# A change to a kernel

A Trainium2 kernel in raw Bass. Each change is traced through the code before it is run; then its result is given, and at the end why.

## The inputs

From the reference program:

~~~python
D_MODEL = 2048
BATCH = 1
SEQ = 256
DEPTH = 2
DEC_BATCH = 8
DEC_SEQ = 8
PAST_LEN = 2048
PAGE_SIZE = 128
M_HEADS = 8
M_DQK = D_MODEL // (2 * M_HEADS)
M_DV = D_MODEL // M_HEADS
M_CHUNK = 64
GATE_CAP = 15.0
H_DK = 128
H_HEADS = D_MODEL // H_DK
H_DV = D_MODEL // H_HEADS
H_FDIM = H_HEADS * H_DK
H_CHUNK = 32
FF_DIM = -(-8 * D_MODEL // (3 * 256)) * 256
N_MLSTM = (DEPTH + 1) // 2
N_HGRN = DEPTH // 2
M_IN = 2 * M_HEADS * M_DQK + 2 * M_HEADS * M_DV + 2 * M_HEADS
H_IN = 2 * H_FDIM + 2 * H_HEADS * H_DV
EPS = 1e-6
kernel_name = 'hybrid_mlstm_hgrn2_step'
_drawn_inputs = setup_inputs
def setup_inputs(seed: int = 0) -> dict:
    key = jax.random.key(seed)
    ks = jax.random.split(key, 24)
    nrm = jax.random.normal
    f32 = jnp.float32
    return {
        'x_prompt': nrm(ks[0], (BATCH, SEQ, D_MODEL), f32),
        'x_sample': nrm(ks[1], (DEC_BATCH, DEC_SEQ, D_MODEL), f32),
        'state_mlstm_C': 0.5 * nrm(ks[2], (N_MLSTM, DEC_BATCH, M_HEADS, M_DQK, M_DV), f32),
        'state_mlstm_n': jnp.abs(nrm(ks[3], (N_MLSTM, DEC_BATCH, M_HEADS, M_DQK), f32)),
        'state_mlstm_m': nrm(ks[4], (N_MLSTM, DEC_BATCH, M_HEADS), f32),
        'state_hgrn_S': 0.5 * nrm(ks[5], (N_HGRN, DEC_BATCH, H_HEADS, H_DK, H_DV), f32),
        'norm_mix_g': 1.0 + 0.02 * nrm(ks[6], (DEPTH, D_MODEL), f32),
        'norm_ffn_g': 1.0 + 0.02 * nrm(ks[7], (DEPTH, D_MODEL), f32),
        'norm_final_g': 1.0 + 0.02 * nrm(ks[8], (D_MODEL,), f32),
        'mlstm_w_in': nrm(ks[9], (N_MLSTM, D_MODEL, M_IN), f32) * D_MODEL ** -0.5,
        'mlstm_b_gates': jnp.concatenate([0.1 * nrm(ks[10], (N_MLSTM, M_HEADS), f32),
                                          3.0 + 3.0 * jax.random.uniform(ks[11], (N_MLSTM, M_HEADS), f32)], axis=-1),
        'mlstm_head_norm_g': 1.0 + 0.02 * nrm(ks[12], (N_MLSTM, M_HEADS * M_DV), f32),
        'mlstm_w_out': nrm(ks[13], (N_MLSTM, M_HEADS * M_DV, D_MODEL), f32) * (M_HEADS * M_DV) ** -0.5,
        'hgrn_w_in': nrm(ks[14], (N_HGRN, D_MODEL, H_IN), f32) * D_MODEL ** -0.5,
        'hgrn_lower_bounds': 0.1 * nrm(ks[15], (DEPTH, H_FDIM), f32),
        'hgrn_g_norm_g': 1.0 + 0.02 * nrm(ks[16], (N_HGRN, H_HEADS * H_DV), f32),
        'hgrn_w_out': nrm(ks[17], (N_HGRN, H_HEADS * H_DV, D_MODEL), f32) * (H_HEADS * H_DV) ** -0.5,
        'ffn_w_up': nrm(ks[18], (DEPTH, D_MODEL, 2 * FF_DIM), f32) * D_MODEL ** -0.5,
        'ffn_w_down': nrm(ks[19], (DEPTH, FF_DIM, D_MODEL), f32) * FF_DIM ** -0.5,
    }
def setup_inputs(seed=0):
    import zlib
    import numpy as np
    out = dict(_drawn_inputs(seed))
    spreads = {}
    factors = {'norm_final_g': 8.181,
     'mlstm_head_norm_g': 3.888,
     'hgrn_g_norm_g': 21.439,
     'norm_ffn_g': 2.93}
    for name, (base, spread) in spreads.items():
        noise = np.random.default_rng([zlib.crc32(name.encode()), seed]).standard_normal(out[name].shape)
        drawn = base * np.exp(spread * noise) if base else spread * noise
        out[name] = __import__('jax').numpy.asarray(drawn.astype(out[name].dtype))
    for name, factor in factors.items():
        out[name] = (out[name] * factor).astype(out[name].dtype)
    return out
~~~

## The kernel

This version passes the check below. Parts that the changes do not touch are left out, as marked.

~~~python
from contextlib import ExitStack
import concourse.bass as bass
from concourse import mybir
P = 128
D = 2048
KT = D // P
TP = 256
NB, TB = 8, 8
TS = NB * TB
T = TP + TS
ROW_GROUPS = 4
TW = T + TS
MH, MDV = 8, 256
# ... lines 14 to 21 left out
FAR = 1e30
# ... lines 23 to 28 left out
class Phase:
    def __init__(self, name, base, iters, per, k, ring, raw_before, weights, rows, columns, banks=2):
        self.name, self.base, self.iters, self.per, self.k = name, base, iters, per, k
        self.ring, self.raw_before, self.weights, self.rows, self.columns = ring, raw_before, weights, rows, columns
# ... lines 33 to 45 left out
class FirstTiles(Phase):
    ORDER = (0, 1, 2, 3, 4, 5, (0, 1), (2, 3), 6, 7)
    def __init__(self, name, base, raw_before, weights):
        super().__init__(name, base, 1, len(self.ORDER), KT, 3, raw_before, weights, weights.rearrange("(k p) m -> p k m", p=P), None)
    def small(self, s):
        return isinstance(self.ORDER[s], tuple)
# ... lines 52 to 63 left out
def plan(w_m_in, w_m_out, w_h_in, w_h_out, w_up, w_down):
    phases, raw = [], [0, 0, 0, 0]
    def add(name, iters, per, k, weights, row0, columns, ring=4, banks=2):
        rows = weights.rearrange("(k p) m -> p k m", p=P)[:, row0:row0 + k, :]
        base = phases[-1].end if phases else 0
        phases.append(Phase(name, base, iters, per, k, ring, list(raw), weights, rows, columns, banks))
        for slot in range(ring):
            raw[slot] += iters * per // ring
    def project(name, weights):
        base = phases[-1].end
        phases.append(FirstTiles(name + "_first", base, list(raw), weights))
        for s in range(phases[-1].per):
            raw[phases[-1].slot(s)] += 1
        add(name, 2, 4, KT, weights, 0, [((8 + s) * P, 4 * P) for s in range(4)])
        phases[-1].first_tile = 8
    def ffn(layer):
        for g, (first, n) in enumerate(GROUPS):
# ... lines 81 to 83 left out
    q, k, v, o = 0, MH * P, 2 * MH * P, 2 * MH * P + MH * MDV
    add("m_in", MH, 6, KT, w_m_in, 0,
        [(k, P), (v, MDV), (v + P, MDV), (q, P), (o, MDV), (o + P, MDV)], ring=3)
# ... lines 87 to 92 left out
def need(engine, semaphore, value):
    if not isinstance(value, int) or value > 0:
        engine.wait_ge(semaphore, value)
def trunk(nc, x_prompt, x_sample, C_in, n_in, m_in, S_in, norm_mix_g, norm_ffn_g, norm_final_g,
# ... lines 97 to 102 left out
    with ExitStack() as ctx:
        ctx.enter_context(nc.allow_non_contiguous_dma(reason="64 stabilisers and 16 biases, one word each"))
        def sb(name, shape, dt=F32):
            return ctx.enter_context(nc.sbuf_tensor(name, shape, dt))
        def sem(name):
            return ctx.enter_context(nc.semaphore(name))
# ... lines 109 to 112 left out
        g_lo = sb("g_lo", [P, KT, T], F32R)
# ... lines 114 to 117 left out
        ones = sb("ones", [P, P])
        tree_mask = sb("tree_mask", [P, len(LEVELS), 3 * 32], I8)
        own_group = sb("own_group", [P, ROW_GROUPS, 32], I8)
        seq_mask = sb("seq_mask", [P, NB])
        half_mask = sb("half_mask", [P, 2])
# ... lines 123 to 129 left out
        eps_col = sb("eps_col", [P, 1])
        n_cols = sb("n_cols", [P, NB, MH])
        n_new = sb("n_new", [P, (NB + 1) * MH])
        gate_cols = sb("gate_cols", [P, 3, 3, MH])
        spread = sb("spread", [P, NB + TS])
        gate_bias = sb("gate_bias", [40, 2])
        m0 = sb("m0", [MH, NB])
# ... lines 137 to 142 stand in the diff
                self.at = at
            def __call__(self, *shape, parts=P):
                n = 1
                for d in shape:
                    n *= d
                assert self.at + n <= ARENA, (self.at, n)
                v = arena[0:parts, self.at:self.at + n]
                self.at += n
# ... lines 151 to 153 left out
        def group(g):
            return slice(32 * g, 32 * g + 32)
# ... lines 156 to 161 left out
        def packed(v):
            return v.rearrange("p (g w) -> p g w", g=4)
# ... lines 164 to 168 left out
        NROWS = T + NB + TS + TW
        R_DECAY, R_INTER, R_EM = T, T + NB, T + NB + TS
        top = Carve(ARENA - (TP + P + TS))
        penal = top(TP + P + TS)
        n_stage = penal[0:(NB + 1) * MH, 0:P]
        rows_main = g_hi[:, KT - 2:, :].rearrange("p a t -> p (a t)")[:, 0:R_EM]
        head_rows = g_lo[:, KT - 2, 0:P]
        carve = Carve()
        x_tok = carve(3, D)
        vec_rows = carve(P, parts=7 * KT)
        bound_rows = carve(P, parts=2 * KT)
        n_rows = carve(P, parts=TS)
# ... lines 181 to 185 left out
        sq_diag = square.rearrange("p a t -> p (a t)")[:, 0:TP + TS]
        tree = carve(len(LEVELS), P)
        row_pick, wg = carve(40), carve(KT, 2 * MH)
        assert carve.at <= ARENA - (TP + P + TS)
        gate_parts = sumsq
        carve = Carve()
        carve.at = 2 * TW + 2 * TW + 2 * T
        z_gate, t_gate, row_b = carve(T), carve(T), carve(T)
# ... lines 194 to 214 stand in the diff
        q_far = carve(SEG)
        at_q1 = carve.at - SEG - T + P
        q_across = arena[:, at_q1:at_q1 + 2 * (T - P)].rearrange("p (a s) -> p a s", a=2)[:, :, 0:SEG]
        hk, k0, hi_T = (carve(TW) for _ in range(3))
        k_exp = h_logf
        at_pairs = carve.at
        pairs = [carve(level_width(l)) for l in LEVELS]
# ... lines 222 to 228 left out
        S = carve(NB, P)
# ... lines 230 to 235 left out
        assert after_levels.at <= at_pairs + sum(level_width(l) for l in LEVELS)
        carve = Carve()
        fa, f_sig, f_full = carve(2, T), carve(2, T), carve(2, T)
        fu = carve(T)
        carve = Carve()
        y_tok = carve(3, D)
        y_T = carve(2, T)
        y_end = carve.at
        assert y_end <= ARENA - (TP + P + TS)
        bank = [ctx.enter_context(nc.psum_tensor(f"bank{i}", [P, 512], F32)) for i in range(8)]
        MX = bank[2:8]
# ... lines 247 to 251 left out
        squares_out = [v[:, 7:14, :].rearrange("p a t -> p (a t)")[:, half * D // 2:(half + 1) * D // 2]
                       for v in (g_hi, g_lo) for half in range(2)]
# ... lines 254 to 256 left out
        NEW_C, NEW_S = (0, 2, 3, 5), (0, 1, 2, 3)
        raw_landed = [sem(f"raw_landed{i}") for i in range(4)]
        passed = sem("passed")
        hi_done, lo_done = sem("hi_done"), sem("lo_done")
        gemm_done, evac_done = sem("gemm_done"), sem("evac_done")
        X_PARTS = ((0, 2), (2, 6), (6, 11), (11, KT))
        x_landed = [sem(f"x_landed{i}") for i in range(len(X_PARTS))]
        mix_landed, gains_landed, vectors_landed, wg_landed = (sem(n + "_landed") for n in ("mix", "gains", "vectors", "wg"))
        ones_ready, consts_ready, masks_ready = sem("ones_ready"), sem("consts_ready"), sem("masks_ready")
        x_turned, cols_turned, cols_kept = sem("x_turned"), sem("cols_turned"), sem("cols_kept")
        zeros_ready, wg_ready = sem("zeros_ready"), sem("wg_ready")
        x_kept_dve, x_kept_act = sem("x_kept_dve"), sem("x_kept_act")
        lb_diff, lb_exp = sem("lb_diff"), sem("lb_exp")
        gate_parts_done, gate_parts_kept, gates_done = sem("gate_parts_done"), sem("gate_parts_kept"), sem("gates_done")
        rows_hi, rows_ready = sem("rows_hi"), sem("rows_ready")
        gates_scaled, gates_capped, gates_summed, gates_exp = sem("gates_scaled"), sem("gates_capped"), sem("gates_summed"), sem("gates_exp")
        sq_cols_ready, sq_diag_ready = sem("sq_cols_ready"), sem("sq_diag_ready")
        rows_turned, rows_kept, m_stored = sem("rows_turned"), sem("rows_kept"), sem("m_stored")
        x_done, x_hi_done, x_sq_done, x_lo_done = sem("x_done"), sem("x_hi_done"), sem("x_sq_done"), sem("x_lo_done")
        sumsq_ready, sum_done, rstd_ready = sem("sumsq_ready"), sem("sum_done"), sem("rstd_ready")
        m_row, m_turned, m_kept, m_expo, m_weights = sem("m_row"), sem("m_turned"), sem("m_kept"), sem("m_expo"), sem("m_weights")
        m_den, m_ratio, m_oturned = sem("m_den"), sem("m_ratio"), sem("m_oturned")
# ... lines 279 to 285 stand in the diff
        g_gsig, g_scaled = sem("g_gsig"), sem("g_scaled")
        g_fsig, g_f, g_logf = sem("g_fsig"), sem("g_f"), sem("g_logf")
        g_sums, g_exps = sem("g_sums"), sem("g_exps")
        g_diff, g_pairexp = [sem(f"g_diff{i}") for i in range(3)], [sem(f"g_pairexp{i}") for i in range(3)]
        g_pair, g_keys, g_turned, g_levels = sem("g_pair"), sem("g_keys"), sem("g_turned"), sem("g_levels")
        g_ikept, g_kkept, g_ihalf, g_o, g_rstd, g_oturned = (sem("g_" + n) for n in ("ikept", "kkept", "ihalf", "o", "rstd", "oturned"))
        g_Sp = sem("g_Sp")
        g_S, g_full, g_hi_done, g_gated = sem("g_S"), sem("g_full"), sem("g_hi_done"), sem("g_gated")
        S_landed, S_stored = sem("S_landed"), sem("S_stored")
        f_a, f_sig_done, f_hidden = sem("f_a"), sem("f_sig_done"), sem("f_hidden")
        y_gained, y_turned, y_kept = sem("y_gained"), sem("y_turned"), sem("y_kept")
        y_scaled_dve, y_scaled_act, y_stored = sem("y_scaled_dve"), sem("y_scaled_act"), sem("y_stored")
# ... lines 298 to 304 left out
        def load_tile(sp, ph, it, s):
            n = ph.base + it * ph.per + s
            base, step = ph.columns[s]
            column = base + it * step if isinstance(it, int) else sp.snap(base + it * step)
            freed = n - 3 + 1
            need(sp, lo_done, 2 * freed if isinstance(it, int) else sp.snap(2 * freed))
            if not isinstance(it, int):
# ... lines 312 to 314 left out
        def half_of(ph, s, half):
            return slice(half * ph.blocks(s) * P // 2, (half + 1) * ph.blocks(s) * P // 2)
# ... lines 317 to 327 left out
        def split_low(dve, ph, it, s, parts=(0, 1)):
            n = ph.base + it * ph.per + s
            for half in parts:
                part = half_of(ph, s, half)
                dve.wait_ge(hi_done, 2 * n + half + 1)
                dve.tensor_tensor(split_into(w_lo, h_lo, ph, s)[:, part], raw[:, ph.slot(s), part],
                                  split_into(w_hi, h_hi, ph, s)[:, part].bitcast(F32), ALU.subtract).then_inc(lo_done, 1)
# ... lines 335 to 345 left out
        def small_tile(pe, ph, s, outs):
            pe.wait_ge(lo_done, 2 * (ph.base + s + 1))
            for t, out in enumerate(outs):
                for i in range(2):
                    c = slice((2 * i + t) * P, (2 * i + t + 1) * P)
# ... lines 351 to 353 left out
                    pe.matmul(out, tile_hi, g_lo[:, k, :], start=False, stop=False)
# ... lines 355 to 373 left out
        def x_tile_dve(dve, r, j, parity, first):
            if NORM_GAIN[r] is not None:
                dve.wait_ge(x_hi_done, r * KT + j + 1)
                dve.scalar_tensor_tensor(h_lo[:, bass.ds(j, 1), :], x[:, bass.ds(j, 1), :],
                                         gains[:, bass.ds(NORM_GAIN[r] + j, 1)],
                                         h_hi[:, bass.ds(j, 1), :].bitcast(F32),
                                         ALU.mult, ALU.subtract).then_inc(x_lo_done, 1)
# ... lines 381 to 391 left out
        def norm_pe(pe, r):
            pe.wait_ge(sumsq_ready, (r + 1) * KT)
            pe.matmul(MX[5][:, 0:T], ones[:, :], sumsq, start=True, stop=True).then_inc(sum_done, 1)
# ... lines 395 to 442 left out
        def _(pool):
# ... lines 444 to 447 left out
            pool.affine_select(out=ident[:, :], in_=ones[:, :], pattern=[[-1, P]], compare_op=ALU.is_equal,
                               fill=0.0, base=0, channel_multiplier=1).then_inc(ones_ready, 1)
# ... lines 450 to 462 left out
            pool.affine_select(out=penal[:, 0:TP], in_=penal[:, 0:TP], pattern=[[1, TP]], compare_op=ALU.is_ge,
                               fill=FAR, base=0, channel_multiplier=-1)
# ... lines 465 to 467 left out
            pool.affine_select(out=tail, in_=tail, pattern=[[TB, NB], [1, TB]], compare_op=ALU.is_ge,
                               fill=FAR, base=0, channel_multiplier=-1)
            pool.affine_select(out=seq_mask[:, :], in_=seq_mask[:, :], pattern=[[-TB, NB]], compare_op=ALU.is_ge,
                               fill=0.0, base=0, channel_multiplier=1)
            starts = [[-80, 2], [-32, 2], [-TB, 2]]
            pool.affine_select(out=quarters, in_=quarters, pattern=starts, compare_op=ALU.is_ge,
                               fill=0.0, base=0, channel_multiplier=1)
            pool.drain()
            pool.affine_select(out=quarters, in_=quarters, pattern=[[-step, n] for step, n in starts], compare_op=ALU.is_ge,
                               fill=0.0, base=TB - 1, channel_multiplier=-1)
            pool.affine_select(out=seq_mask[:, :], in_=seq_mask[:, :], pattern=[[TB, NB]], compare_op=ALU.is_ge,
                               fill=0.0, base=TB - 1, channel_multiplier=-1)
            pool.affine_select(out=tail, in_=tail, pattern=[[-TB, NB], [0, TB]], compare_op=ALU.is_ge,
                               fill=FAR, base=0, channel_multiplier=1)
# ... lines 482 to 488 left out
            levels = [(tree[:, i, :].rearrange("p (n h r) -> p n h r", h=2, r=l)[:, :, 1, :], P // (2 * l), l)
                      for i, l in enumerate(LEVELS[1:])]
# ... lines 491 to 495 left out
            for v, n, l in levels:
                pool.affine_select(out=v, in_=v, pattern=[[-2 * l, n], [0, l]], compare_op=ALU.is_ge,
                                   fill=0.0, base=0, channel_multiplier=1)
            pool.affine_select(out=diag, in_=diag, pattern=[[-1, P]], compare_op=ALU.is_equal,
                               fill=0.0, base=0, channel_multiplier=1)
            pool.affine_select(out=own_group[:, :, :], in_=own_group[:, :, :], pattern=[[-32, ROW_GROUPS], [0, 32]],
                               compare_op=ALU.is_ge, fill=0.0, base=0, channel_multiplier=1)
            pool.drain()
            for v, n, l in levels:
                pool.affine_select(out=v, in_=v, pattern=[[2 * l, n], [0, l]], compare_op=ALU.is_ge,
                                   fill=0.0, base=l - 1, channel_multiplier=-1)
            pool.affine_select(out=own_group[:, :, :], in_=own_group[:, :, :], pattern=[[32, ROW_GROUPS], [0, 32]],
                               compare_op=ALU.is_ge, fill=0.0, base=31, channel_multiplier=-1)
            pool.drain()
            for j in range(1, ROW_GROUPS):
# ... lines 511 to 516 left out
            pool.affine_select(out=sample, in_=sample, pattern=[[0, len(LEVELS)], [0, 32]], compare_op=ALU.is_ge,
                               fill=0.0, base=TS - 1, channel_multiplier=-1).then_inc(masks_ready, 1)
# ... lines 519 to 521 left out
            pool.dma_start(m_prompt[0].rearrange("a h -> h a"), row_m[0:MH, TP - 1:TP]).then_inc(m_stored, 16)
            pool.dma_start(m_out[0].rearrange("b h -> h b"), row_m[0:MH, TP + TB - 1:T:TB]).then_inc(m_stored, 16)
            pool.wait_ge(m_stored, 32)
            def store_C(h):
                pool.wait_ge(m_C1, h + 1)
                apart(pool)
                at = h
                pool.dma_start(C_dst[bass.ds(at, 1)], C).then_inc(C_stored, 16)
                pool.dma_start(C_prompt[0, 0, bass.ds(at, 1)], C_p).then_inc(C_stored, 16)
# ... lines 531 to 537 left out
            pool.dma_start(n_out[0].rearrange("b h c -> (b h) c"), n_stage[0:TS, :]).then_inc(n_stored, 16)
            pool.dma_start(n_prompt[0, 0], n_stage[TS:TS + MH, :]).then_inc(n_stored, 16)
# ... lines 540 to 542 left out
            def store_S(h):
                pool.wait_ge(g_S, h + 1)
                apart(pool)
                at = h
                pool.dma_start(S_dst[bass.ds(at, 1)], S).then_inc(S_stored, 16)
                pool.dma_start(S_prompt[0, 0, bass.ds(at, 1)], S_p).then_inc(S_stored, 16)
# ... lines 549 to 555 left out
        def _(act):
# ... lines 557 to 574 left out
            for at, out in enumerate(squares_out):
                b, half = divmod(at, 2)
                last = act.activation(out, x_tok[:, b, half * D // 2:(half + 1) * D // 2], ACT.Square,
                                      accum_out=sq_cols[:, at:at + 1])
# ... lines 579 to 581 left out
            def gate_rows():
# ... lines 583 to 590 left out
                act.activation(t_gate[32:32 + MH], t_gate[32:32 + MH], ACT.Ln, bias=ones[32:32 + MH, 0:1]).then_inc(gates_capped, 1)
# ... lines 592 to 595 left out
                act.activation(rows8[:, R_EM:R_EM + TP], row_m[0:MH, 0:TP], ACT.Exp, scale=-1.0)
                act.activation(in_quarters(rows8[:, R_EM + TP:]), packed(row_m[0:MH, TP:T]), ACT.Exp, scale=-1.0)
# ... lines 598 to 601 left out
            def m2(h):
                act.wait_ge(m_turned, h + 1)
                need(act, m_C1, h)
                act.activation(k_tok, MX[2][:, 0:3 * P].rearrange("p (a b) -> p a b", a=3), ACT.Copy)
                act.wait_ge(m_expo, h + 1)
                act.activation(spread[:, :], MX[0][:, T:T + NB + TS], ACT.Copy).then_inc(m_kept, 1)
                act.activation(att[:, 0:TP + P], att[:, 0:TP + P], ACT.Exp, scale=-1.0)
                act.activation(in_quarters(att[:, TP + P:]), in_quarters(att[:, TP + P:]), ACT.Exp, scale=-1.0).then_inc(m_weights, 1)
# ... lines 610 to 616 stand in the diff
                act.wait_ge(m_den, h + 1)
                for b in range(3):
                    last = act.activation(hs_tok[:, b, :], NUMERATORS[b][:, 0:MDV], ACT.Square, accum_out=sums[:, b:b + 1])
                last.then_inc(m_sq, 1)
                act.wait_ge(m_ratio, h + 1)
                act.activation(m_rs, sums, ACT.Ln, scale=1.0 / MDV, bias=eps_col[:, :])
                act.drain()
                act.activation(m_rs, m_rs, ACT.Exp, scale=-0.5).then_inc(m_rstd, 1)
# ... lines 625 to 647 left out
            def keep_y(j, parity):
# ... lines 649 to 651 left out
                at = j * P if isinstance(j, int) else act.snap(j * P)
                act.activation(y_tok[:, 0:2, bass.ds(at, P)], tile[:, 0:TP].rearrange("p (b c) -> p b c", b=2), ACT.Copy)
                act.activation(y_tok[0:TS, 2:3, bass.ds(at, P)],
                               tile[0:TS, TP:TP + P].rearrange("p (b c) -> p b c", b=1), ACT.Copy).then_inc(y_kept, 1)
# ... lines 656 to 673 left out
            def ffn(layer, r_in, r_out):
                pairs = 0
                for g, (first, n) in enumerate(GROUPS):
# ... lines 677 to 815 left out
        def _(dve):
# ... lines 817 to 831 left out
            for j in range(KT):
                dve.wait_ge(x_hi_done, j + 1)
                need(dve, x_kept_act, (j + 1) // 2)
                dve.scalar_tensor_tensor(h_lo[:, j, :], TURNED[j % 5][:, 0:T], gains[:, j:j + 1], h_hi[:, j, :].bitcast(F32),
                                         ALU.mult, ALU.subtract).then_inc(x_lo_done, 1)
# ... lines 837 to 848 left out
            dve.scalar_tensor_tensor(raw[0:TS, 3, :], x_tok[0:TS, 2, :], 1.0, x_tok[0:TS, 2, :], ALU.mult, ALU.mult,
                                     accum_out=sq_cols[0:TS, 4:5])
# ... lines 851 to 856 left out
            for b, n in enumerate((P, P, TS)):
# ... lines 858 to 860 left out
            def gate_rows():
# ... lines 862 to 864 left out
                for v, fill in ((sum_restart, 0.0), (max_restart, -FAR)):
                    dve.memset(v[0:MH, 0:1], fill)
                    dve.memset(v[0:MH, TP:T:TB], fill)
                dve.wait_ge(cols_turned, 2)
                dve.tensor_copy(bound_cols[:, 2:4, :], bank[3][:, 0:2 * KT].rearrange("p (l k) -> p l k", l=2))
                dve.tensor_copy(n_cols[:, :, :], bank[3][:, 2 * KT:2 * KT + TS].rearrange("p (b h) -> p b h", b=NB))
# ... lines 871 to 881 left out
                for l in range(2):
                    last = dve.tensor_tensor(bound_cols[:, l, :], bound_cols[:, 2 + l, :], bounds[:, 0, :], ALU.subtract)
# ... lines 884 to 897 left out
                dve.tensor_tensor(row_a[0:MH, 0:T], row_a[0:MH, 0:T], row_b[0:MH], ALU.subtract)
                dve.drain()
                dve.tensor_copy(row_m[0:MH], row_a[0:MH, 0:T])
                dve.tensor_copy(row_a[0:MH, T:TW], row_a[0:MH, TP:T])
                dve.drain()
                dve.tensor_scalar(row_m[0:MH, 0:1], row_a[0:MH, 0:1], 0.0, None, ALU.max)
                dve.tensor_tensor(row_m[0:MH, TP:T:TB], row_a[0:MH, TP:T:TB], m0[:, :], ALU.max)
                dve.drain()
                M = rows8[:, 0:T]
                dve.tensor_tensor_scan(M, max_restart[0:MH], row_m[0:MH], 0.0, ALU.add, ALU.max)
                dve.drain()
                M_seq = M[:, TP:T].rearrange("p (b t) -> p b t", b=NB)
                M_end = M_seq[:, :, TB - 1:TB]
                dve.tensor_tensor(row_m[0:MH], row_b[0:MH], M, ALU.add)
                dve.tensor_scalar(row_w[0:MH, 0:TP], row_a[0:MH, 0:TP], M[:, TP - 1:TP], None, ALU.subtract)
                dve.tensor_tensor(row_w[0:MH, TP:T].rearrange("p (b t) -> p b t", b=NB),
                                  row_a[0:MH, TP:T].rearrange("p (b t) -> p b t", b=NB),
                                  M_end.to_broadcast((MH, NB, TB)), ALU.subtract)
                dve.tensor_tensor(row_w[0:MH, T:TW].rearrange("p (b t) -> p b t", b=NB),
                                  row_a[0:MH, T:TW].rearrange("p (b t) -> p b t", b=NB),
                                  M_end.to_broadcast((MH, NB, TB)), ALU.subtract)
                dve.tensor_tensor(rows8[:, R_DECAY:R_INTER], m0[:, :], M[:, TP + TB - 1:T:TB], ALU.subtract)
                dve.tensor_tensor(rows8[:, R_INTER:R_EM].rearrange("p (b t) -> p b t", b=NB),
                                  m0[:, :].rearrange("p (b a) -> p b a", a=1).to_broadcast((MH, NB, TB)), M_seq,
                                  ALU.subtract).then_inc(gates_summed, 1)
            def lower_bounds():
# ... lines 924 to 933 left out
                dve.tensor_tensor(bounds[:, 0, :], bounds[:, 0, :], bound_cols[:, 2, :], ALU.subtract)
                dve.drain()
                dve.tensor_scalar(bounds[:, 1, :], bounds[:, 0, :], -1.0, 1.0, ALU.mult, ALU.add)
            def keep_gate_columns():
                dve.wait_ge(rows_turned, 1)
                turned = MX[1][:, 0:3 * 3 * MH].rearrange("p (w b h) -> p w b h", w=3, b=3)
                dve.tensor_copy(gate_cols[:, :, :, :], turned).then_inc(rows_kept, 1)
                dve.wait_ge(rows_hi, 1)
# ... lines 942 to 948 stand in the diff
            def evac_scaled(out, b, scale=None, cols=slice(0, T)):
                src = bank[b][:, cols]
                if scale is None:
                    return dve.tensor_tensor(out, src, rstd[:, cols], ALU.mult)
                return dve.scalar_tensor_tensor(out, src, scale, rstd[:, cols], ALU.mult, ALU.mult)
            def evac_twice(out, b, scale=None):
                evac_scaled(out[:, 0:T], b, scale)
                return evac_scaled(out[:, T:TW], b, scale, slice(TP, T))
# ... lines 957 to 965 left out
            def m1(h):
                need(dve, m_turned, h)
                dve.tensor_scalar(head_rows, ones[:, :], head_of_row[:, bass.ds(h, 1)], None, ALU.mult).then_inc(m_row, 1)
            def m2(h):
                dve.wait_ge(m_turned, h + 1)
                for out, src, blk in ((slice(0, TP), slice(0, TP), 0), (slice(TP, TP + P), slice(P, TP), 1)):
                    dve.scalar_tensor_tensor(att[:, out], MX[0][:, src], gate_cols[:, 0, blk, bass.ds(h, 1)],
                                             penal[:, out], ALU.subtract, ALU.max)
                dve.scalar_tensor_tensor(in_quarters(att[:, TP + P:]), packed(MX[0][:, TP:T]), gate_cols[:, 0, 2, bass.ds(h, 1)],
                                         packed(penal[:, TP + P:]), ALU.subtract, ALU.max).then_inc(m_expo, 1)
# ... lines 976 to 982 stand in the diff
                dve.tensor_copy(n_head.rearrange("p (b a) -> p b a", a=1), n_cols[:, :, bass.ds(h, 1)])
                dve.tensor_tensor(one_by_one(q_old), by_group(qT[:, TP:T]), by_group(spread[:, NB:]), ALU.mult).then_inc(m_qw, 1)
            def m5(h):
                dve.wait_ge(m_scores, h + 1)
# ... lines 987 to 996 stand in the diff
                    b = sequence(g, u)
                    last = dve.scalar_tensor_tensor(C[:, b, :], C[:, b, :], spread[:, b:b + 1],
                                                    MX[NEW_C[g]][:, u * MDV:(u + 1) * MDV], ALU.mult, ALU.add)
                return last
            def m6(h):
                dve.wait_ge(m_num, h + 1)
                for b in range(3):
                    last = dve.tensor_copy(den[:, b:b + 1], NUMERATORS[b][:, MDV:MDV + 1])
# ... lines 1005 to 1008 left out
                dve.tensor_tensor(den.rearrange("p (b a) -> p b a", a=1), den.rearrange("p (b a) -> p b a", a=1),
                                  gate_cols[:, 2, :, bass.ds(h, 1)], ALU.max)
# ... lines 1011 to 1020 left out
                for b in range(3):
                    last = dve.tensor_scalar(hs_tok[:, b, :], NUMERATORS[b][:, 0:MDV], den_inv[:, b:b + 1], None, ALU.mult)
                last.then_inc(m_hs, 1)
                dve.wait_ge(m_new0, h + 1)
                need(dve, C_stored, 32 * h)
                dve.tensor_copy(C_p, MX[4][:, 0:MDV])
                dve.tensor_copy(n_new[:, bass.ds(h + NB * MH, 1)], MX[4][:, MDV:MDV + 1])
                dve.tensor_tensor(n_kept.rearrange("p (b a) -> p b a", a=1), n_cols[:, :, bass.ds(h, 1)],
                                  spread[:, 0:NB].rearrange("p (b a) -> p b a", a=1), ALU.mult)
                dve.drain()
                dve.tensor_tensor(n_new[:, 0:NB * MH].rearrange("p (b h) -> p b h", b=NB)[:, :, bass.ds(h, 1)],
                                  n_kept.rearrange("p (b a) -> p b a", a=1),
                                  MX[4][:, MDV + 8:MDV + 8 + NB].rearrange("p (b a) -> p b a", a=1), ALU.add).then_inc(m_Cp, 1)
            def m7(h):
                dve.wait_ge(m_oturned, h + 1)
                dve.wait_ge(m_sig, h + 1)
                for i in range(2):
                    dve.scalar_tensor_tensor(g_hi[:, bass.ds(h * 2 + i, 1), :], M_TURNED[i][:, 0:T].rearrange("p (a t) -> p a t", a=1),
                                             gains[:, bass.ds(GAIN_M + i + h * 2, 1)], oT[:, i:i + 1, :], ALU.mult, ALU.mult)
                for i in range(2):
# ... lines 1041 to 1051 stand in the diff
                new_C(2)
                new_C(3).then_inc(m_C1, 1)
            def m_body(it, before):
                for s in range(6):
                    split_low(dve, M_IN, it, s)
                    if s == 0:
                        m_evac(before, 5)
                        m6(before)
# ... lines 1060 to 1084 left out
            def x_evac(ph, r, it, s):
# ... lines 1086 to 1091 left out
                if r is not None:
                    dve.wait_ge(evac_done, ph.base + n + 1)
                    dve.sem_inc(x_done, 1)
                    x_tile_dve(dve, r, j, s % 2, isinstance(j, int) and j == 0)
# ... lines 1096 to 1139 left out
            def ffn(layer, r_in, previous, behind_first=None):
                for g, (first, n) in enumerate(GROUPS):
                    up, down = by_name[f"up{layer}{g}"], by_name[f"down{layer}{g}"]
                    pairs = layer * (FF // P) + first
                    def evac(it, s):
# ... lines 1145 to 1159 left out
                        dve.tensor_tensor(g_lo[:, bass.ds(pair, 1), :], f_full[:, u:u + 1, :],
                                          g_hi[:, bass.ds(pair, 1), :].bitcast(F32), ALU.subtract).then_inc(f_hidden, 1)
# ... lines 1162 to 1177 left out
            def m_end0():
                dve.wait_ge(m_stored, 32)
# ... lines 1180 to 1195 left out
            def keep_normalisers():
                dve.wait_ge(n_turned, 1)
                dve.tensor_copy(n_stage, MX[0][0:(NB + 1) * MH, 0:P]).then_inc(n_done, 1)
# ... lines 1199 to 1312 left out
            def h10(h):
                dve.wait_ge(g_hi_done, h + 1)
                dve.tensor_tensor(g_lo[:, bass.ds(h, 1), :], h_y.rearrange("p (a t) -> p a t", a=1),
                                  g_hi[:, bass.ds(h, 1), :].bitcast(F32), ALU.subtract).then_inc(g_gated, 1)
# ... lines 1317 to 1388 left out
            for part in range(2):
                c = slice(part * D // 2, (part + 1) * D // 2)
                if part == 1:
                    dve.wait_ge(y_kept, KT)
                for b, n in ((0, P), (2, TS)):
# ... lines 1394 to 1396 left out
        def _(pe):
# ... lines 1398 to 1411 left out
            for j in range(KT):
                if j == X_PARTS[1][0]:
                    multiply_zeros(8, bank[1])
                for q, (j0, j1) in enumerate(X_PARTS):
# ... lines 1416 to 1423 left out
                for b, n in enumerate((P, P, TS)):
# ... lines 1425 to 1430 left out
            def gate_products(first, end):
# ... lines 1432 to 1435 left out
                for k in range(first, end):
                    last = pe.matmul(MX[0][32 * (k % 4):32 * (k % 4) + 2 * MH, 0:T], wg[:, k, :], x[:, k, :], start=(k < 4), stop=(k >= KT - 4),
                                     skip_group_check=True)
                return last
            def beside_second_tile(k):
# ... lines 1441 to 1445 left out
                if k == 11:
                    pe.wait_ge(sq_diag_ready, 1)
                    for b, n in enumerate((P, P, TS)):
                        last = pe.matmul(MX[5][:, b * P:b * P + n], ones[:, :], sq_diag[:, b * P:b * P + n], start=True, stop=True)
# ... lines 1450 to 1453 left out
                    pe.transpose(bank[3][:, 2 * KT:2 * KT + TS], n_rows, ident[0:TS, 0:TS])
# ... lines 1455 to 1480 left out
                turn(2, vT[:, 0, :])
                turn(3, vT[:, 1, :]).then_inc(m_vturned, 1)
            def m4(h):
                pe.wait_ge(m_expo, h + 1)
                pe.wait_ge(evac_done, M_IN.base + 6 * h + 4)
                pe.matmul(MX[0][:, 0:TP], kT[:, 0:P], qT[:, 0:TP], start=True, stop=True)
                pe.matmul(MX[0][:, TP:TP + P], kT[:, P:TP], qT[:, P:TP], start=True, stop=True)
                pe.matmul(MX[0][:, TP + P:TP + P + TS], kT[:, TP:TW], qT[:, TP:T], start=True, stop=True).then_inc(m_scores, 1)
# ... lines 1489 to 1496 stand in the diff
                pe.wait_ge(C_landed, 16 * (h + 1))
                for u in range(2):
                    for g in range(ROW_GROUPS):
                        pe.matmul(MX[5][group(g), 0:MDV], old_queries(q_old, g, u), C[:, 2 * g + u, :],
                                  start=(u == 0), stop=(u == 1), skip_group_check=True)
                for u in range(2):
                    for g in range(ROW_GROUPS):
                        pe.matmul(MX[5][group(g), MDV:MDV + 1], old_queries(q_old, g, u), n_head[:, 2 * g + u:2 * g + u + 1],
                                  start=False, stop=(u == 1), skip_group_check=True)
# ... lines 1506 to 1522 stand in the diff
                for i in range(2):
                    c = slice(i * P, (i + 1) * P)
                    for b in range(2):
                        pe.transpose(M_TURNED[i][:, b * P:(b + 1) * P], hs_tok[:, b, c], ident[:, :])
                    last = pe.transpose(M_TURNED[i][:, TP:TP + P].rearrange("p (u g r) -> p u g r", u=2, g=4), hs_tok[:, 2, c], picked_first)
                last.then_inc(m_oturned, 1)
                pe.wait_ge(m_vhalf, h + 1)
                need(pe, m_C1, h)
                new_C().then_inc(m_new1, 1)
# ... lines 1532 to 1551 left out
            def turn_y(j, parity):
                pe.wait_ge(y_gained, j + 1)
                need(pe, y_kept, j - 1)
                for b, n in enumerate((P, P, TS)):
                    last = pe.transpose(MX[parity][0:n, b * P:(b + 1) * P], y_T[:, parity, b * P:b * P + n], ident[:, :])
                last.then_inc(y_turned, 1)
            def x_phase(ph, before_k, first_tile=0):
# ... lines 1559 to 1561 left out
                for s in range(first_tile, 4):
                    products(pe, ph, 0, s, g_hi, g_lo, before_k if s == 0 else between(0, s))
                with pe.Fori(1, ph.iters) as it:
                    for s in range(4):
                        products(pe, ph, it, s, g_hi, g_lo, between(it, s))
            def ffn(layer, r_in):
                for g, (first, n) in enumerate(GROUPS):
# ... lines 1569 to 1580 left out
            def first_rest(ph, gated, states_new, heads, small_outs):
                pe.wait_ge(gated, heads)
                for s in (4, 5):
                    products(pe, ph, 0, s, g_hi, g_lo, None, s % 2)
# ... lines 1585 to 1587 left out
                for s in (8, 9):
                    products(pe, ph, 0, s, g_hi, g_lo, None, s % 2)
            products(pe, M_FIRST, 0, 0, g_hi, g_lo, None, 0)
            m6(MH - 1)
            for s in range(1, 4):
                products(pe, M_FIRST, 0, s, g_hi, g_lo, None, s % 2)
            first_rest(M_FIRST, m_gated, m_C1, MH, [MX[i][:, 0:T] for i in (1, 4, 0, 2)])
            x_phase(M_OUT, None)
            pe.transpose(MX[0][0:(NB + 1) * MH, 0:P], n_new[:, :], ident[:, :]).then_inc(n_turned, 1)
            ffn(0, 1)
            def near_products(li, left, right):
                for b in range(near_width(li) // 32):
                    for j in range(ROW_GROUPS if b < 2 else 2):
                        c = slice(b * P + 32 * j, b * P + 32 * j + 32)
                        last = pe.matmul(LEVEL[li][group(j), 32 * b:32 * b + 32], left[:, c], right[:, c], start=True, stop=True)
                return last
            def turn_values(h):
# ... lines 1605 to 1609 left out
                for b, src in enumerate((k_last, k0[:, P:TP], k0[:, TP:TW])):
                    pe.transpose(K_TURNED[:, b * P:(b + 1) * P], src, ident[:, :])
                pe.matmul(ACROSS, k0[:, 0:P], q_across, start=True, stop=True).then_inc(g_turned, 1)
            def by_columns(h):
                pe.wait_ge(g_pair, h + 1)
                for a in range(2):
                    for j in range(2):
                        pe.matmul(FAR_LEVEL[group(j), a * SEG:(a + 1) * SEG], k_far[:, a, 32 * j:32 * j + 32],
                                  q0[:, a * P + SEG:(a + 1) * P], start=True, stop=True)
                for b in range(2):
                    for j in (0, 2):
                        c = b * P + 32 * j
                        pe.matmul(LEVEL[0][group(j), 32 * b:32 * b + 32], pairs[0][:, c:c + 32], pairs[0][:, c + 32:c + 64],
# ... lines 1623 to 1627 left out
                for u in range(2):
                    for g in range(ROW_GROUPS):
                        last = pe.matmul(OLD[group(g)], old_queries(hq_old, g, u), S[:, 2 * g + u, :],
                                         start=(u == 0), stop=(u == 1), skip_group_check=True)
                last.then_inc(g_levels, 1)
            def h7(h):
# ... lines 1634 to 1636 left out
                pe.matmul(out[:, 0:P], scores[:, 0:P], i_tok[:, 0, :], start=False, stop=True, skip_group_check=True)
                pe.matmul(out[:, P:TP], scores[:, P:TP], i_tok[:, 1, :], start=False, stop=False, skip_group_check=True)
                pe.matmul(out[:, P:TP], scores_far, i_tok[:, 0, :], start=False, stop=True, skip_group_check=True)
                pe.matmul(out[:, TP:TP + P], scores[:, TP:], i_tok[:, 2, :], start=False, stop=True, skip_group_check=True)
                for b in range(2):
                    pe.matmul(MX[4][:, 0:P], hk_tok[:, b, :], i_tok[:, b, :], start=(b == 0), stop=(b == 1))
                for g in range(ROW_GROUPS):
                    last = pe.matmul(MX[NEW_S[g]][:, 0:2 * P], hk_tok[group(g), 2, :], i_half[group(g), :], start=True, stop=True)
# ... lines 1645 to 1668 left out
            pe.wait_ge(masks_ready, 1)
# ... lines 1670 to 1673 left out
            def last_heads(tile, k):
                at = (tile, k)
# ... lines 1676 to 1718 left out
~~~

## The check

Each version is built for the chip and then run in the instruction-level simulator with its race detector on. The run must end, and the outputs must be finite and agree with the reference within bounds. A version can fail by a data race, a semaphore race, a deadlock, NaN or inf, wrong values, a read of memory that it has not written, or a refusal by the build. The simulator fills memory that was never written with NaN and refuses most reads of bytes that still belong to an earlier tile.

## Change 1, to the kernel above

~~~diff
--- before.py
+++ after.py
@@ -137,6 +137,11 @@
         head_of_row = sb("head_of_row", [P, MH])
         GAIN_MIX, GAIN_FFN, GAIN_FINAL, GAIN_M, GAIN_H = (0, KT), (2 * KT, 3 * KT), 4 * KT, 5 * KT, 6 * KT
         ARENA = 9392
+        VW = MDV + 2
+        PARTS_AT, PARTS = 4976, 2 * (3 * VW + 3 * P + TP + 2 * P) + 2 * MDV + NB
+        with ExitStack() as same_place:
+            same_place.enter_context(nc.sbuf_tensor("below_parts", [P, PARTS_AT], F32))
+            parts = same_place.enter_context(nc.sbuf_tensor("parts", [P, PARTS], F32R))
         arena = sb("arena", [P, ARENA])
         class Carve:
             def __init__(self, at=0):
@@ -194,21 +199,30 @@
         row_a, row_w = carve(TW), carve(TW)
         sum_restart, max_restart = carve(T), carve(T)
         rows8 = carve(NROWS, parts=MH)
+        carve.at = 5730
+        row_m = carve(T)
         carve = Carve()
         kT, qT = carve(TW), carve(T)
         vT, oT = carve(2, TW), carve(2, T)
         k_tok = carve(3, P)
-        v_tok = carve(3, MDV + 1)
-        wk = carve(3, P)
-        v_half = carve(2 * MDV)
         att = carve(TP + 2 * P)
         C_p = carve(MDV)
         hs_tok = carve(3, MDV)
         n_kept, n_head = carve(NB), carve(NB)
         den, den_inv, den_inv2, sums, m_rs = (carve(3) for _ in range(5))
-        row_m = carve(T)
         q_old = carve(2 * (P + TB))
-        assert carve.at <= ARENA - (TP + P + TS), carve.at
+        assert carve.at <= PARTS_AT, carve.at
+        assert PARTS_AT + PARTS <= ARENA - (TP + P + TS), PARTS
+        v_hi, v_lo = (parts[:, i * 3 * VW:(i + 1) * 3 * VW].rearrange("p (a b) -> p a b", a=3) for i in range(2))
+        in_parts_at = 6 * VW
+        wk_hi, wk_lo = (parts[:, in_parts_at + i * 3 * P:in_parts_at + (i + 1) * 3 * P].rearrange("p (a b) -> p a b", a=3)
+                        for i in range(2))
+        in_parts_at += 6 * P
+        att_hi, att_lo = (parts[:, in_parts_at + i * (TP + 2 * P):in_parts_at + (i + 1) * (TP + 2 * P)] for i in range(2))
+        in_parts_at += 2 * (TP + 2 * P)
+        v_half_lo = parts[:, in_parts_at:in_parts_at + 2 * MDV]
+        seq_mask_r = parts[:, in_parts_at + 2 * MDV:]
+        v_half_hi = g_lo[:, KT - 2:, :].rearrange("p a t -> p (a t)")[:, P:P + 2 * MDV]
         C = raw[:, 3, :].rearrange("p (b v) -> p b v", b=NB)
         carve = Carve()
         hf, hg, hg_sig, hq, h_logf, hA, q_exp, q0 = (carve(T) for _ in range(8))
@@ -279,7 +293,7 @@
         m_wk, m_vturned, m_vkept, m_qw = sem("m_wk"), sem("m_vturned"), sem("m_vkept"), sem("m_qw")
         m_scores, m_att, m_num, m_hs = sem("m_scores"), sem("m_att"), sem("m_num"), sem("m_hs")
         m_sq, m_sig, m_rstd, m_gated = sem("m_sq"), sem("m_sig"), sem("m_rstd"), sem("m_gated")
-        m_new0, m_new1, m_vhalf = sem("m_new0"), sem("m_new1"), sem("m_vhalf")
+        m_new0, m_new1, m_vhalf, m_vlo = sem("m_new0"), sem("m_new1"), sem("m_vhalf"), sem("m_vlo")
         m_Cp, m_C0, m_C1 = sem("m_Cp"), sem("m_C0"), sem("m_C1")
         C_landed, C_stored = sem("C_landed"), sem("C_stored")
         n_turned, n_done, n_stored = sem("n_turned"), sem("n_done"), sem("n_stored")
@@ -610,7 +624,7 @@
             def m4(h):
                 act.wait_ge(m_vturned, h + 1)
                 for i in range(2):
-                    last = act.activation(v_tok[:, :, i * P:(i + 1) * P],
+                    last = act.activation(v_hi[:, :, i * P:(i + 1) * P],
                                           MX[2 + i][:, 0:3 * P].rearrange("p (a b) -> p a b", a=3), ACT.Copy)
                 last.then_inc(m_vkept, 1)
             def m6(h):
@@ -942,7 +956,11 @@
                 dve.tensor_tensor(rows_main[32:32 + MH], rows8[:, 0:R_EM], rows_main[0:MH].bitcast(F32),
                                   ALU.subtract).then_inc(rows_ready, 1)
                 dve.drain()
-                dve.memset(v_tok[:, :, MDV:MDV + 1], 1.0)
+                dve.wait_ge(masks_ready, 1)
+                dve.tensor_copy(seq_mask_r, seq_mask[:, :])
+                for v, fill in ((v_hi, 1.0), (v_lo, 0.0)):
+                    for c, value in ((MDV, fill), (MDV + 1, 0.0)):
+                        dve.tensor_scalar(v[:, :, c:c + 1], ones[:, 0:3].rearrange("p (a b) -> p a b", b=1), value, None, ALU.mult)
                 dve.memset(att[:, TP + P:], 0.0)
                 dve.memset(q_old, 0.0)
                 dve.drain()
@@ -976,7 +994,11 @@
             def m3(h):
                 dve.wait_ge(m_kept, h + 1)
                 for blk in range(3):
-                    last = dve.tensor_scalar(wk[:, blk, :], k_tok[:, blk, :], gate_cols[:, 1, blk, bass.ds(h, 1)], None, ALU.mult)
+                    dve.tensor_scalar(wk_hi[:, blk, :], k_tok[:, blk, :], gate_cols[:, 1, blk, bass.ds(h, 1)], None, ALU.mult)
+                dve.drain()
+                for blk in range(3):
+                    last = dve.scalar_tensor_tensor(wk_lo[:, blk, :], k_tok[:, blk, :], gate_cols[:, 1, blk, bass.ds(h, 1)],
+                                                    wk_hi[:, blk, :].bitcast(F32), ALU.mult, ALU.subtract)
                 last.then_inc(m_wk, 1)
             def m4(h):
                 dve.drain()
@@ -987,10 +1009,21 @@
                 dve.wait_ge(m_weights, h + 1)
                 dve.tensor_tensor(att[:, 0:TP + P], att[:, 0:TP + P], MX[0][:, 0:TP + P], ALU.mult)
                 dve.tensor_tensor(in_quarters(att[:, TP + P:]), in_quarters(att[:, TP + P:]),
-                                  packed(MX[0][:, TP + P:TP + P + TS]), ALU.mult).then_inc(m_att, 1)
+                                  packed(MX[0][:, TP + P:TP + P + TS]), ALU.mult)
+                dve.drain()
+                dve.tensor_copy(att_hi, att)
+                dve.drain()
+                dve.tensor_tensor(att_lo, att, att_hi.bitcast(F32), ALU.subtract).then_inc(m_att, 1)
                 dve.wait_ge(m_vkept, h + 1)
-                for u in range(2):
-                    last = dve.tensor_scalar(v_half[:, u * MDV:(u + 1) * MDV], v_tok[:, 2, 0:MDV], half_mask[:, u:u + 1], None, ALU.mult)
+                for i in range(2):
+                    last = dve.tensor_tensor(v_lo[:, :, i * P:(i + 1) * P], MX[2 + i][:, 0:3 * P].rearrange("p (a b) -> p a b", a=3),
+                                             v_hi[:, :, i * P:(i + 1) * P].bitcast(F32), ALU.subtract)
+                last.then_inc(m_vlo, 1)
+                dve.drain()
+                for v_part, v in ((v_half_hi, v_hi), (v_half_lo, v_lo)):
+                    for u in range(2):
+                        last = dve.tensor_scalar(v_part[:, u * MDV:(u + 1) * MDV], v[:, 2, 0:MDV].bitcast(F32),
+                                                 half_mask[:, u:u + 1], None, ALU.mult)
                 last.then_inc(m_vhalf, 1)
             def new_C(g):
                 for u in range(2):
@@ -1041,11 +1074,11 @@
                     dve.scalar_tensor_tensor(oT[:, i, :], M_TURNED[i][:, 0:T], gains[:, bass.ds(GAIN_M + i + h * 2, 1)], oT[:, i, :],
                                              ALU.mult, ALU.mult)
                 dve.drain()
+                dve.wait_ge(m_new1, h + 1)
                 for i in range(2):
                     last = dve.tensor_tensor(g_lo[:, bass.ds(h * 2 + i, 1), :], oT[:, i:i + 1, :],
                                              g_hi[:, bass.ds(h * 2 + i, 1), :].bitcast(F32), ALU.subtract)
                 last.then_inc(m_gated, 1)
-                dve.wait_ge(m_new1, h + 1)
                 new_C(0)
                 new_C(1).then_inc(m_C0, 1)
             def m8(h):
@@ -1489,8 +1522,14 @@
             picked_first = ident[:, :].rearrange("p (g u r) -> p u g r", g=4, u=2)
             picked = ident[:, :].rearrange("p (g r) -> p g r", g=4)[:, :, 0:PICKED]
             def new_C():
-                for g in range(ROW_GROUPS):
-                    last = pe.matmul(MX[NEW_C[g]][:, 0:2 * MDV], wk[group(g), 2, :], v_half[group(g), :], start=True, stop=True)
+                for i, (keys, values) in enumerate(((wk_hi, v_half_hi), (wk_hi, v_half_lo), (wk_lo, v_half_hi))):
+                    for g in range(ROW_GROUPS):
+                        last = pe.matmul(MX[NEW_C[g]][:, 0:2 * MDV], keys[group(g), 2, :], values[group(g), :],
+                                         start=(i == 0), stop=(i == 2))
+                return last
+            def in_parts(out, left, right, columns, start, stop, skip=False):
+                for i, (a, b) in enumerate(((left[0], right[0]), (left[0], right[1]), (left[1], right[0]))):
+                    last = pe.matmul(out, a[:, columns], b, start=start and i == 0, stop=stop and i == 2, skip_group_check=skip)
                 return last
             def old_states(h):
                 pe.wait_ge(m_qw, h + 1)
@@ -1506,17 +1545,19 @@
             def m5(h):
                 old_states(h)
                 pe.wait_ge(m_att, h + 1)
-                pe.wait_ge(m_vkept, h + 1)
-                pe.matmul(MX[2][:, 0:MDV + 1], att[:, 0:P], v_tok[:, 0, :], start=True, stop=True)
-                pe.matmul(MX[3][:, 0:MDV + 1], att[:, P:TP], v_tok[:, 0, :], start=True, stop=False)
-                pe.matmul(MX[3][:, 0:MDV + 1], att[:, TP:TP + P], v_tok[:, 1, :], start=False, stop=True)
-                pe.matmul(MX[5][:, 0:MDV + 1], att[:, TP + P:], v_tok[:, 2, :], start=False, stop=True,
-                          skip_group_check=True).then_inc(m_num, 1)
+                pe.wait_ge(m_vlo, h + 1)
+                weights = (att_hi, att_lo)
+                values = [(v_hi[:, blk, :], v_lo[:, blk, :]) for blk in range(3)]
+                in_parts(MX[2][:, 0:VW], weights, values[0], slice(0, P), True, True)
+                in_parts(MX[3][:, 0:VW], weights, values[0], slice(P, TP), True, False)
+                in_parts(MX[3][:, 0:VW], weights, values[1], slice(TP, TP + P), False, True)
+                in_parts(MX[5][:, 0:VW], weights, values[2], slice(TP + P, TP + 2 * P), False, True, True).then_inc(m_num, 1)
                 need(pe, m_gated, h)
                 pe.wait_ge(m_wk, h + 1)
-                for b in range(2):
-                    pe.matmul(MX[4][:, 0:MDV + 1], wk[:, b, :], v_tok[:, b, :], start=(b == 0), stop=(b == 1))
-                pe.matmul(MX[4][:, MDV + 8:MDV + 8 + NB], wk[:, 2, :], seq_mask[:, :], start=True, stop=True).then_inc(m_new0, 1)
+                for blk in range(2):
+                    in_parts(MX[4][:, 0:VW], (wk_hi[:, blk, :], wk_lo[:, blk, :]), values[blk], slice(0, P), blk == 0, blk == 1)
+                pe.matmul(MX[4][:, MDV + 8:MDV + 8 + NB], wk_hi[:, 2, :], seq_mask_r, start=True, stop=False)
+                pe.matmul(MX[4][:, MDV + 8:MDV + 8 + NB], wk_lo[:, 2, :], seq_mask_r, start=False, stop=True).then_inc(m_new0, 1)
             def m6(h):
                 pe.wait_ge(m_hs, h + 1)
                 pe.wait_ge(m_Cp, h + 1)
~~~

### Trace

1. The hunks, in order.
   - Constants: `VW=258`, `PARTS_AT=4976`, `PARTS`, and an F32R tensor `parts` released before `arena` takes the same place.
   - Carves: `row_m` is fixed at 5730. `v_tok`, `wk` and `v_half` become hi/lo views in `parts`, and `v_half_hi` goes into `g_lo[:, KT-2:]`.
   - Semaphore `m_vlo` is new.
   - ACT m4 writes `v_hi`.
   - `keep_gate_columns` waits `masks_ready`, then fills `seq_mask_r` and columns 256 and 257 of `v_hi` and `v_lo`.
   - DVE m3 splits `wk`. DVE m5 splits `att`, writes `v_lo` from MX[2] and MX[3], then both `v_half`s.
   - DVE m7 waits `m_new1` before writing `g_lo`.
   - PE `new_C` and m5 use three products in F32R on MX[0], MX[2..5].

2. Space. PARTS = 2*(774+384+256+256)+512+8 = 3860, so `parts` covers words 4976..8836. The limit is 9392-448 = 8944. The m carve is kT 384, qT 704, vT 1472, oT 2112, k_tok 2496, att 3008, C_p 3264, hs_tok 4032, the two n vectors 4048, five threes 4063, q_old 4335. That is at most 4976. Both asserts hold, and penal at 8944 is untouched. The byte offset 19904 is a multiple of 32.

3. Views in `parts`: v_hi 4976..5750, v_lo 5750..6524, wk_hi 6524..6908, wk_lo 6908..7292, att_hi 7292..7804, att_lo 7804..8316, v_half_lo 8316..8828, seq_mask_r 8828..8836. They are disjoint and fill 3860 exactly.

4. Who still lives there? The gate carve starts at 2176: z_gate 2496, t_gate 2816, row_b 3136, row_a 3520, row_w 3904, sum_restart 4224, max_restart 4544, rows8 5320. `row_m` is 5730..6050. The old sum 2496+771+384+512+512+256+768+16+15 is 5730, so `row_m` has not moved; the buffers around it have. It now lies under the end of v_hi and the first 300 words of v_lo.

5. `keep_gate_columns` fills. v_hi columns are at 5232, 5490 and 5748 (two words each); v_lo columns are at 6006, 6264 and 6522. Words 5232-5233 are in the R_EM part of rows8, whose transposes precede `rows_turned`. Words 5748-5749 are `row_m` indices 18 and 19, and 6006-6007 are indices 276 and 277. The stores read index 255 and 263, 271, 279 and so on by 8. None is hit here. The ACT exponentials of `row_m` feed rows8, before the transposes. `dve.wait_ge(masks_ready, 1)` follows only Pool work that precedes the m stores, and it also covers the read of `seq_mask` and Pool's `tree`. The q_old memset (4063..4335) and the att memset (2880..3008) fall on DVE's own sum_restart, max_restart and row_b, which it has finished.

6. The first writes in head 0. ACT m4(0) writes v_hi block 2 at 5492..5748, `row_m` indices 0..17, which the stores do not read. DVE m5(0) writes `v_lo[:, :, i * P:(i + 1) * P]` on all 128 partitions. Block 0 covers 5750..6006, `row_m` indices 20..275. That includes 255, read by `pool.dma_start(m_prompt[0]..., row_m[0:MH, TP - 1:TP])`, and 263 and 271, read by the `m_out` store.

7. Does anything order that write after the stores? Their completion is `m_stored`. Its printed waits are Pool's `pool.wait_ge(m_stored, 32)` and DVE's `m_end0`. DVE m5(0) waits `m_scores`, `m_weights` and `m_vkept`. Those lead to PE m4 and its `m_expo` and `evac_done`, to ACT m2, and to ACT m4 via `m_vturned`. None passes through Pool after the stores. `masks_ready` is raised by Pool before them. `need(dve, C_stored, 32 * h)`, which would carry Pool's wait on `m_stored`, is vacuous at h=0 and anyway sits in m6, after m5. The Trainium skill says of DMA that the ordering an author has is the full completion semaphore. The call site of `m_end0` is left out; its name and its place beside `keep_normalisers` point to the end of the last head, after head 0. On the printed lines, DVE's write of index 255 and the DMA's read of it are unordered.

8. `v_half_hi` occupies flat words 128..640 of g_lo rows 14 and 15; `head_rows` takes 0..128. For h up to 6, m7 writes rows up to 13. For h=7 it writes 14 and 15, and the moved `dve.wait_ge(m_new1, h + 1)` closes that. PE raises `m_new1` after `m_oturned` and `m_vhalf` with `need(pe, m_C1, h)`, none of which needs `m_gated` of the same head, so there is no cycle. The next head's write of `v_half` follows m7's wait.

9. PSUM. DVE reads MX[2] and MX[3] for `v_lo` after `m_vkept`, so ACT's read has finished; PE writes them only after `pe.wait_ge(m_vlo, h + 1)`. `old_states` writes MX[5] alone. MX[5] columns 0:258: `start` cleared each quadrant's bits, and column 257 has a clear bit, so the first product overwrites and the others add. In MX[4], the group 0:258 ends before the group at 264..272 starts. `new_C` holds four groups open in four different banks. These close.

10. Reuse across heads. ACT m4(1) overwrites v_hi after `m_vturned` 2; PE turns head 1 after m6(0), which waited `m_vhalf` 1, and DVE's last read of v_hi precedes that. att_hi of head 1 follows `m_num` 1 through DVE m6. wk of head 1 follows `m_new1` through m7. `wk_lo`, `att_lo` and `v_half` each sit behind a `dve.drain()`. All 512 att columns are written, the gaps by the memset.

11. Operands. Both sides of every new matmul are F32R, written by ACT or DVE instructions with F32R outputs. Widths 258, 512 and 8 are even. Dropping the lo-times-lo product is small. Buffers behind the lines left out around `square` and `sumsq` cannot be placed; no fault is shown there.

12. Weighing. Arithmetic, PSUM groups, space and head-to-head reuse hold. One fault is met in head 0: `v_lo` overwrites `row_m` words that Pool's DMA reads, with no printed wait between. In time the stores probably finish long before, so the values would be right, but the race detector asks for an ordering. The forecast is a data race, tempered by the call site of `m_end0` that is left out.

Verdict before the run: it fails with a data race (chance of passing: 36 in 100).

### Result

The version failed with a data race.

~~~text
RaceCondition: Single-core race (core 0)
WRITE(parts) without proper synchronization with prior op READ(arena) that updates m_stored to 32, but this WRITE only waited on m_stored >= 0. The prior op is SDMA packets on SWDGE queue 0 (qPoolDynamic) engines 8,9,10,11,12,13,14,15 (#7 on engine 0).
Prior Instruction I-1140 :  PL DMACopy out=[dt.float32@out_8_dram_set:[[1, 8], [8, 8], [1, 1]]] in=[dt.float32@arena_set+5993:[[9392, 8], [8, 8], [1, 1]]] queue=qPoolDynamic mode=Copy oob_is_err=True cce_op=AluOpType.bypass single_packet=False ant_dge_precooked=False  update:S[m_stored]+=16
Current Instruction I-3288 : DVE TensorTensor wait:S[m_vkept]>=1 out=[dt.float32r@parts_set+774:[[3860, 128], [258, 3], [1, 128]]] in=[dt.float32@bank4_set:[[512, 128], [1, 384]], dt.float32@parts_set:[[3860, 128], [258, 3], [1, 128]]] op=AluOpType.subtract 
~~~

## Trying a fix

Steps 6 and 7 found this fault. The current instruction I-3288 is the `v_lo` subtract on `parts_set+774`; the prior I-1140 is the `m_out` store reading from `arena_set+5993`, `row_m` index 263. The write must wait for both stores, `m_stored` 32.

~~~diff
--- before.py
+++ after.py
@@ -1016,4 +1016,5 @@
                 dve.tensor_tensor(att_lo, att, att_hi.bitcast(F32), ALU.subtract).then_inc(m_att, 1)
                 dve.wait_ge(m_vkept, h + 1)
+                dve.wait_ge(m_stored, 32)
                 for i in range(2):
                     last = dve.tensor_tensor(v_lo[:, :, i * P:(i + 1) * P], MX[2 + i][:, 0:3 * P].rearrange("p (a b) -> p a b", a=3),
~~~

Two stores of 16 make 32, so both reads of `row_m` are complete before `v_lo` is written. The stores precede every `store_C` in Pool's program, and no printed wait makes them need `m5`, so no cycle is expected; later heads pass at once. The column fills and `v_hi` miss the stored words. Space is unchanged. The risk is a second fault behind this one, in `v_half_lo`, `v_half_hi` or a later reuse, though the trace's remaining steps hold. Chance of passing: 85 in 100.

The patched version passed the check.

The run confirms that `dve.wait_ge(m_stored, 32)` before `v_lo` closes the race and that no second fault shows in the simulator; the patched version was not run on a chip. The patch cures the fault and keeps the change whole. Head 0's `v_lo` writes can no longer overlap the two stores. In later heads the wait is already met and adds nothing.

## Why change 1 failed

A wait for a DMA's full completion count orders a compute engine's write after the DMA's read: the engine waits for it, or for something that follows such a wait on another engine. This rests on the Trainium skill's DMA page, which gives the completion semaphore as the ordering that a kernel author has. Before the change nothing in the head phase was carved over `row_m`, so the stores needed no wait on DVE's side until `m_end0`. On a chip a late read would store wrong stabilisers; nothing prevents it, though the timing is not run.

The trace in hindsight. Steps 6 and 7 decided it. The recounts of space, offsets and fill columns in steps 2 to 5 agree with the code. Step 6 lists block 0 and its hits at 255, 263 and 271, which fall to the `i=1` write; the reported `i=0` write covers 6008..6135 in block 1 and collides there, at indices 279 to 319. Step 1 gives three products to all of m5, but the `seq_mask_r` group has two, one of `wk_hi` and one of `wk_lo`; the fault does not turn on this. Step 7 rested partly on the left-out call site of `m_end0`; the message's `m_stored >= 0` settles that doubt. Step 11 left the buffers round `square` and `sumsq` open, and the patched version, which differs from the failing one only by the wait, shows no checker fault there.

To carry over. When a second tensor is laid over an arena, intersect each new view with every older buffer that may still be read or written, DMA sources and destinations included, and find what orders each such access before the first overlapping write. For a DMA, a wait for its full completion count does this, by the writing engine or passed on to it by another.
